# A change to a kernel

A Trainium2 kernel in raw Bass. Each change is traced through the code before it is run; then its result is given, and at the end why.

## The inputs

From the reference program:

~~~python
D_MODEL = 1024
BATCH = 1
SEQ = 512
DEPTH = 2
N_EVEN = (DEPTH + 1) // 2
N_ODD = DEPTH // 2
ALPHA = (2 * DEPTH) ** 0.25
BETA = (8 * DEPTH) ** -0.25
LN_EPS = 1e-5
SC_WIDTH = D_MODEL
SC_KERNEL = 3
SSM_INNER = D_MODEL
SSM_HEADDIM = 64
SSM_HEADS = SSM_INNER // SSM_HEADDIM
SSM_GROUPS = 2
SSM_STATE = 128
SSM_CONV = 4
SSM_CHUNK = 128
SSM_XBC = SSM_INNER + 2 * SSM_GROUPS * SSM_STATE
MIX0_IN = 3 * SC_WIDTH + SSM_INNER + SSM_XBC + SSM_HEADS
MIX0_OUT = SC_WIDTH + SSM_INNER
FOX_HEADS = 16
FOX_HEADDIM = D_MODEL // FOX_HEADS
FOX_WIDTH = FOX_HEADS * FOX_HEADDIM
FOX_IN = 3 * FOX_WIDTH + FOX_HEADS
FOX_BLOCK = 128
D_FF = 2816
FFN_KERNEL = 3
DEPTH_2 = 1
HEAD_DIM = 64
DIFF_HEADS = 8
DIFF_VDIM = 2 * HEAD_DIM
NSA_HEADS = 16
NSA_GROUPS = 4
NSA_HPG = NSA_HEADS // NSA_GROUPS
CMP_BLOCK = 32
CMP_STRIDE = 16
CMP_HIDDEN = 256
SEL_BLOCK = 64
SEL_TOP = 16
WINDOW = 512
FORCED_SCORE = 1e4
D_FF_2 = 4 * D_MODEL
ROPE_THETA = 10000.0
EPS = 1e-6
Q_BLOCK = 128
def setup_inputs(seed=0):
    out = dict(first_inputs(seed))
    for name, value in second_inputs(seed + 1).items():
        if name != "x":
            out[name + "_2"] = value
    return out
def setup_inputs(seed=0):
    import zlib
    import numpy as np
    out = dict(_drawn_inputs(seed))
    spreads = {}
    factors = {'ssm_conv_b': 5.913,
     'ssm_d': 2.97,
     'ssm_norm_g': 8.0,
     'ffn_conv_b': 8.0,
     'ln_mix_g_2': 3.545,
     'diff_q_norm_g_2': 6.493,
     'diff_k_norm_g_2': 6.451,
     'diff_lambda_q1_2': 7.604,
     'diff_lambda_k1_2': 6.443,
     'diff_lambda_q2_2': 3.028,
     'diff_subln_g_2': 7.355,
     'nsa_q_norm_g_2': 8.0,
     'nsa_k_norm_g_2': 8.0,
     'cmp_pos_k_2': 8.0,
     'cmp_pos_v_2': 3.751,
     'ln_mlp_g_2': 3.297}
    for name, (base, spread) in spreads.items():
        noise = np.random.default_rng([zlib.crc32(name.encode()), seed]).standard_normal(out[name].shape)
        drawn = base * np.exp(spread * noise) if base else spread * noise
        out[name] = __import__('jax').numpy.asarray(drawn.astype(out[name].dtype))
    for name, factor in factors.items():
        out[name] = (out[name] * factor).astype(out[name].dtype)
    return out
~~~

## The kernel

This version passes the check below. Parts that the changes do not touch are left out, as marked.

~~~python
import math
from collections import namedtuple
from contextlib import ExitStack
import numpy as np
import concourse.bass as bass
from concourse import mybir
F32, F32R, BF16 = mybir.dt.float32, mybir.dt.float32r, mybir.dt.bfloat16
ALU = mybir.AluOpType
ACT = mybir.ActivationFunctionType
AX = mybir.AxisListType.X
P = 128
SEQ, DM = 512, 1024
NC_ = SEQ // P
KT = DM // P
DEPTH = 2
ALPHA = (2 * DEPTH) ** 0.25
# ... lines 17 to 21 left out
FT = DFF // P
# ... lines 23 to 31 left out
def build(nc, A, out):
# ... lines 33 to 35 left out
    def place(name, shape, dt=F32, at=None):
        size = int(np.prod(shape[1:])) * (2 if dt == BF16 else 4)
        if at is None:
# ... lines 39 to 43 left out
    def sems(prefix, names):
        return namedtuple(prefix, names)(*[sem(f"{prefix}_{n}") for n in names.split()])
    def shared(prefix, names):
        return (namedtuple(prefix, names + " at"), namedtuple(prefix + "_at", names),
                {n: sem(f"{prefix}_{n}") for n in names.split()}, {n: 0 for n in names.split()})
# ... lines 49 to 55 left out
    WH = place("WH", [P, 2, 1024], F32R)
    WL = place("WL", [P, 2, 1024], F32R)
    X = place("X", [P, KT, SEQ])
# ... lines 59 to 91 left out
        return place(name, shape, dt, at=arena + int(kb * 1024))
    PS = ctx.enter_context(nc.psum_tensor("PS", [P, 8, 512], F32))
# ... lines 94 to 101 left out
    def hi(act, b, U, i, u):
        slot = u % 2
        act.wait_ge(raw_loaded[slot], 16 * ((b + u) // 2 + 2) + 8 * U * i)
        act.wait_ge(unit_done, b + u + 1 + U * i)
        act.activation(WH[:, slot, :], RAW[:, slot, :], ACT.Copy).then_inc(hi_ready, 1)
    def lo(dve, b, U, i, u):
        slot = u % 2
        dve.wait_ge(hi_ready, b + u + 3 + U * i)
        dve.tensor_tensor(WL[:, slot, :], RAW[:, slot, :], WH[:, slot, :], ALU.subtract).then_inc(lo_ready, 1)
    def mm3(pe, o, wh, wl, ah, al, first, last, rhs_is_weight=False):
        if rhs_is_weight:
            pe.matmul(o, ah, wh, start=first, stop=False)
            pe.matmul(o, al, wh, start=False, stop=False)
            return pe.matmul(o, ah, wl, start=False, stop=last)
        pe.matmul(o, wh, ah, start=first, stop=False)
        pe.matmul(o, wh, al, start=False, stop=False)
        return pe.matmul(o, wl, ah, start=False, stop=last)
    def at_start(i, u):
        return isinstance(i, int) and i == 0 and u == 0
    def unit_fm(pe, b, U, i, u, o, ah, al, tile_ready=None):
        slot = u % 2
        pe.wait_ge(lo_ready, b + u + 1 + U * i)
        for k in range(KT):
            if tile_ready is not None and at_start(i, u):
                tile_ready(k)
            last = mm3(pe, o, WH[:, slot, k * P:(k + 1) * P], WL[:, slot, k * P:(k + 1) * P],
                       ah[:, k, :], al(k) if callable(al) else al[:, k, :], k == 0, k == KT - 1)
        last.then_inc(unit_done, 1)
    early_s = shared("early", "half hi lo")
    ex, e0, e1, em = (turn(early_s, half=2, hi=2, lo=2) for _ in range(4))
    def early_hi(act, b, s):
        for u in range(2):
            act.wait_ge(raw_loaded[u], 16 * ((b + u) // 2 + 2))
            act.wait_ge(s.half, s.at.half + u + 1)
            act.activation(WH[:, u, 0:512], RAW[:, u, 0:512], ACT.Copy).then_inc(s.hi, 1)
    def rest_hi(act, b, u):
        act.wait_ge(unit_done, b + u + 1)
        act.activation(WH[:, u, 512:1024], RAW[:, u, 512:1024], ACT.Copy).then_inc(hi_ready, 1)
    def early_lo(dve, b, s):
        for u in range(2):
            dve.wait_ge(s.hi, s.at.hi + u + 1)
            dve.tensor_tensor(WL[:, u, 0:512], RAW[:, u, 0:512], WH[:, u, 0:512], ALU.subtract).then_inc(s.lo, 1)
    def rest_lo(dve, b, u):
        dve.wait_ge(hi_ready, b + u + 3)
        dve.tensor_tensor(WL[:, u, 512:1024], RAW[:, u, 512:1024], WH[:, u, 512:1024], ALU.subtract).then_inc(lo_ready, 1)
    def unit_halves(pe, b, u, o, ah, al, s):
        for k in range(KT):
            if k == 0:
                pe.wait_ge(s.lo, s.at.lo + u + 1)
            if k == 4:
                pe.wait_ge(lo_ready, b + u + 3)
            last = mm3(pe, o, WH[:, u, k * P:(k + 1) * P], WL[:, u, k * P:(k + 1) * P], ah[:, k, :],
                       al(k) if callable(al) else al[:, k, :], k == 0, k == KT - 1)
        last.then_inc(unit_done, 1)
    def unit_pair(pe, b, banks, tile_ready, ah=XH, al=XL, early=None):
        for k in range(KT):
            tile_ready(k)
            for u in range(2):
                if k == 0:
                    pe.wait_ge(lo_ready, b + u + 1)
                last = mm3(pe, banks[u], WH[:, u, k * P:(k + 1) * P], WL[:, u, k * P:(k + 1) * P],
                           ah[:, k, :], al(k) if callable(al) else al[:, k, :], k == 0, k == KT - 1)
                if k == 3 and early is not None:
# ... lines 165 to 167 left out
    def unit_tm(pe, b, U, i, u, banks, k0, before=None, tile_ready=None):
        slot = u % 2
        pe.wait_ge(lo_ready, b + u + 1 + U * i)
        for k in range(2):
            w = slice(k * 512, (k + 1) * 512)
            if tile_ready is not None:
                tile_ready(k0 + k)
            for c in range(NC_):
                if k0 + k == 0 and before is not None:
                    before(c)
                last = mm3(pe, banks(c), WH[:, slot, w], WL[:, slot, w],
# ... lines 179 to 256 left out
    def barrier(e, key, wait=True):
# ... lines 258 to 349 left out
    def setup_act(act):
        act.wait_ge(su.zero, 1)
        act.activation(NM[:, 0:1], EPS[:, 0:1], ACT.Copy)
        def tile(f):
            if f % 2:
                act.wait_ge(su.tr, f + 1)
                act.activation(XH[:, f, :], PS[:, 2 + f % 6, :], ACT.Copy).then_inc(su.hi, 1)
                act.activation(X[:, f, :], PS[:, 2 + f % 6, :], ACT.Copy).then_inc(su.eva, 1)
            else:
                act.wait_ge(su.evd, f // 2 + 1)
                act.activation(XH[:, f, :], X[:, f, :], ACT.Copy).then_inc(su.hi, 1)
        tile(0)
        tile(1)
        for u in range(2):
            act.wait_ge(raw_loaded[u], 16)
            act.wait_ge((su.r0, su.r1)[u], 16)
            act.activation(WH[:, u, :], RAW[:, u, :], ACT.Copy).then_inc(hi_ready, 1)
        for f in range(2, KT):
            tile(f)
        narrow_split_act(act)
    def setup_dve(dve):
        def out_of_psum(f):
            dve.wait_ge(su.tr, f + 1)
            dve.tensor_copy(X[:, f, :], PS[:, 2 + f % 6, :]).then_inc(su.evd, 1)
        def low(f):
            dve.wait_ge(su.hi, f + 1)
            if f % 2:
                dve.wait_ge(su.eva, f // 2 + 1)
            dve.tensor_tensor(XL[:, f, :], X[:, f, :], XH[:, f, :], ALU.subtract).then_inc(su.xl, 1)
        out_of_psum(0)
        out_of_psum(2)
        low(0)
        for u in range(2):
            dve.wait_ge(hi_ready, u + 1)
            dve.tensor_tensor(WL[:, u, :], RAW[:, u, :], WH[:, u, :], ALU.subtract).then_inc(lo_ready, 1)
        for f in range(1, KT):
            if f in (4, 6):
                out_of_psum(f)
            low(f)
        narrow_split_dve(dve)
    def params_pe(pe):
        pe.wait_ge(su.par, 16 * len(PARAM_ROWS))
        for g in range(5):
            last = pe.transpose(PS[:, 6 + g // 4, (g % 4) * P:(g % 4) * P + ROWS_OF[g]], PROW[0:ROWS_OF[g], g, :],
                                IDF[0:ROWS_OF[g], 0:ROWS_OF[g]])
        last.then_inc(su.tr, 1)
    def params_dve(dve):
        dve.wait_ge(su.tr, KT + 1)
        for g in range(5):
            dve.tensor_copy(PCOL[:, COL_OF[g]:COL_OF[g] + ROWS_OF[g]],
                            PS[:, 6 + g // 4, (g % 4) * P:(g % 4) * P + ROWS_OF[g]])
        dve.drain()
    def narrow_split_act(act):
        act.wait_ge(su.small, 48)
        act.activation(SW[0][0][:, :, :], SWR[:, :, 0:32], ACT.Copy).then_inc(su.sw, 1)
        act.activation(SW[1][0][:, :, :], SWR[:, :, 32:80], ACT.Copy).then_inc(su.sw, 1)
    def narrow_split_dve(dve):
        dve.wait_ge(su.sw, 2)
        dve.tensor_tensor(SW[0][1][:, :, :], SWR[:, :, 0:32], SW[0][0][:, :, :], ALU.subtract).then_inc(su.sw, 1)
        dve.tensor_tensor(SW[1][1][:, :, :], SWR[:, :, 32:80], SW[1][0][:, :, :], ALU.subtract).then_inc(su.sw, 1)
    YH = a_("YH", 0, [P, 16, SEQ], F32R)
    YL = a_("YL", 32, [P, 16, SEQ], F32R)
    XSF = a_("XSF", 64, [P, KT, SEQ])
    BF = a_("BF", 80, [P, 2, SEQ])
    CF = a_("CF", 84, [P, 2, SEQ])
    XP = a_("XP", 96, [P, 4, SEQ + 8])
    XQ = a_("XQ", 104.25, [P, 4, SEQ])
    ACST = a_("ACST", 116.25, [HEADS, SEQ])
    LT = a_("LT", 104, [P, 7, SEQ])
    SQ = (0, 1, 5, 6)
    norm_s = shared("norm", "res sum ev mean cent sq ssq var std dg bc tmp px hi xl")
    def norm_turn(xl=KT):
        return turn(norm_s, res=KT, sum=1, ev=2, mean=1, cent=KT, sq=KT, ssq=4, var=1, std=1, dg=1, bc=1, tmp=KT,
                    px=KT, hi=KT if xl else 0, xl=xl)
    def rms_turn(cent):
        return turn(norm_s, ev=1, cent=cent, sq=KT, ssq=4, var=1, std=1, dg=1, bc=1, tmp=KT, hi=KT, xl=KT)
    def normed(pe, s):
        return lambda k: pe.wait_ge(s.xl, s.at.xl + k + 1)
    FOLD = 1.0 / (64 * DM)
    def fold_pe(pe, bank, tile, ready, done, n=2):
        w = P // n
        for j in range(KT // n):
            ready(j)
            for hh in range(n):
                last = pe.matmul(PS[w * hh:w * hh + w, bank, :], ONES[:, 0:w], tile(n * j + hh), start=j == 0,
                                 stop=j == KT // n - 1)
            done(j, last)
# ... lines 437 to 447 stand in the diff
    def ssq_pe(pe, s, nth=1, bufs=SQ):
        fold_pe(pe, 0, lambda m: LT[:, bufs[m % len(bufs)], :], lambda j: pe.wait_ge(s.sq, s.at.sq + 2 * j + 2),
                lambda j, last: last.then_inc(s.ssq, 1))
        pe.wait_ge(s.ev, s.at.ev + nth)
        for c in range(NC_):
            last = pe.matmul(PS[:, 6, c:c + 1], LT[:, 2, c * P:(c + 1) * P], ONES[:, 0:1], start=True, stop=True)
        last.then_inc(s.var, 1)
        fill_pe(pe, 5)
        pe.wait_ge(s.dg, s.at.dg + 1)
        pe.matmul(PS[:, 7, :], ONES[:, :], LT[:, 4, :], start=True, stop=True).then_inc(s.bc, 1)
        fill_pe(pe, 8)
    def evac_act(act, s, bank, nth, scale=FOLD):
        act.activation(LT[:, 2, :], PS[:, bank, :], ACT.Copy, scale=scale).then_inc(s.ev, 1)
    def square_act(act, s, ready, nth, eps, bufs=SQ):
        n = len(bufs)
        for m in range(KT):
            ready(m)
            if m >= n:
                act.wait_ge(s.ssq, s.at.ssq + (m - n) // 2 + 1)
            act.activation(LT[:, bufs[m % n], :], X[:, m, :], ACT.Square).then_inc(s.sq, 1)
        act.wait_ge(s.ssq, s.at.ssq + 4)
        evac_act(act, s, 0, nth)
        act.wait_ge(s.var, s.at.var + 1)
# ... lines 471 to 480 stand in the diff
                act.wait_ge(s.tmp, s.at.tmp + m + 1)
                act.activation(XH[:, m, :], LT[:, SQ[m % 4], :], ACT.Identity, bias=PCOL[:, b + m:b + m + 1],
                               scale=PCOL[:, g + m:g + m + 1]).then_inc(s.hi, 1)
    def rstd_dve(dve, s):
        dve.wait_ge(s.std, s.at.std + 1)
        dve.reciprocal(LT[:, 3, 4:4 + NC_], LT[:, 3, 0:NC_])
        dve.drain()
# ... lines 488 to 498 stand in the diff
        dve.wait_ge(s.mean, s.at.mean + 1)
        for m in range(KT):
            dve.tensor_tensor(X[:, m, :], X[:, m, :], PS[:, 1, :], ALU.subtract).then_inc(s.cent, 1)
        rstd_dve(dve, s)
        for m in range(KT + 2):
            if m < KT:
                if m >= 4:
                    dve.wait_ge(s.px, s.at.px + m - 3)
                    if split:
                        dve.wait_ge(s.hi, s.at.hi + m - 3)
                dve.tensor_tensor(LT[:, SQ[m % 4], :], X[:, m, :], PS[:, 7, :], ALU.mult).then_inc(s.tmp, 1)
            if split and m >= 2:
                k = m - 2
                dve.wait_ge(s.px, s.at.px + k + 1)
                dve.wait_ge(s.hi, s.at.hi + k + 1)
                dve.tensor_tensor(XL[:, k, :], X[:, k, :], XH[:, k, :], ALU.subtract).then_inc(s.xl, 1)
    def ln_pool(pool, s, g, b):
        for m in range(KT):
            pool.wait_ge(s.tmp, s.at.tmp + m + 1)
            pool.tensor_scalar(X[:, m, :], LT[:, SQ[m % 4], :], PCOL[:, g + m:g + m + 1], PCOL[:, b + m:b + m + 1],
                               ALU.mult, ALU.add).then_inc(s.px, 1)
    def rms_act(act, s, g, ready, bufs=SQ):
        square_act(act, s, ready, 1, 1, bufs)
        for m in range(KT):
            act.wait_ge(s.tmp, s.at.tmp + m + 1)
            act.activation(XH[:, m, :], LT[:, SQ[m % 4], :], ACT.Copy, scale=PCOL[:, g + m:g + m + 1]).then_inc(s.hi, 1)
    def rms_dve(dve, s, g, bank_ready=None, after_res=None):
        if bank_ready is not None:
            for m in range(KT):
                bank_ready(dve, m)
                dve.tensor_tensor(X[:, m, :], X[:, m, :], PS[:, m, :], ALU.add).then_inc(s.cent, 1)
            after_res(dve)
        rstd_dve(dve, s)
        for m in range(KT + 2):
            if m < KT:
                dve.tensor_tensor(LT[:, SQ[m % 4], :], X[:, m, :], PS[:, 7, :], ALU.mult).then_inc(s.tmp, 1)
                dve.drain()
            if m >= 2:
                k = m - 2
                dve.wait_ge(s.hi, s.at.hi + k + 1)
                dve.scalar_tensor_tensor(out=XL[:, k, :], in0=LT[:, SQ[k % 4], :], scalar=PCOL[:, g + k:g + k + 1],
                                         in1=XH[:, k, :], op0=ALU.mult, op1=ALU.subtract).then_inc(s.xl, 1)
    tail_s = shared("tail", "bank")
    def tail_of(name):
        return (name, turn(tail_s, bank=6))
    def bank_ready(tail):
        name, s = tail
        def wait(e, m):
            if m % 4 == 3:
                e.wait_ge(unit_done, first[name] + size[name][0] * size[name][1] - (m == 3))
            else:
                e.wait_ge(s.bank, s.at.bank + m // 4 * 3 + m % 4 + 1)
        return wait
    def split_tail(fn, e, name):
        def body(i):
            for u in range(2):
                if not (isinstance(i, int) and 2 * i + u == 2 * size[name][1] - 1):
                    ring_step(fn, e, name, i, u)
# ... lines 557 to 569 stand in the diff
                        arrives(u, 2 * i + k)
                    for m in range(4):
                        w = slice(k * 512 + m * P, k * 512 + (m + 1) * P)
# ... lines 573 to 579 stand in the diff
            if behind is not None and at_start(i, 0):
                pe.wait_ge(stage_end, 4 * passed["pe"])
        loop(pe, name, body, peel=1 if arrives is None else n - 1, peel_last=True)
    def split_only(fn, e, name):
        def body(i):
            for u in range(size[name][0]):
                ring_step(fn, e, name, i, u)
        loop(e, name, body)
    FH = a_("FH", 0, [P, FT, SEQ], F32R)
    FL = a_("FL", 44, [P, FT, SEQ], F32R)
    UP = a_("UP", 88, [P, 4, SEQ + 8])
    UT = a_("UT", 97, [P, 4, SEQ])
    FY = a_("FY", 105, [P, 2, SEQ])
    ffn_s = shared("ffn", "copied conv silu y hi")
    def ffn_turn():
        return turn(ffn_s, copied=4 + 2 * FT, conv=4 + 2 * FT, silu=2 + FT, y=FT, hi=2 + FT)
    def ffn_up_pe(pe, l, s, tile_ready, es):
        name = f"up{l}"
        def body(i):
            if at_start(i, 0):
                unit_pair(pe, first[name], (PS[:, 0, :], PS[:, 1, :]), tile_ready, early=es)
                for u in range(2):
                    pe.wait_ge(s.copied, s.at.copied + u + 3)
                    unit_halves(pe, first[name], u, PS[:, 2 + u, :], XH, XL, es)
                return
            for u in range(4):
                if not at_start(i, 0):
                    pe.wait_ge(s.copied, s.at.copied + 4 * i + u + 1)
                unit_fm(pe, first[name], 4, i, u, PS[:, u, :], XH, XL)
        loop(pe, name, body, peel=1)
    def ffn_up_act(act, l, s):
        name = f"up{l}"
        act.drain().then_inc(s.copied, 4)
        act.drain().then_inc(s.silu, 2)
        act.drain().then_inc(s.hi, 2)
        def body(i):
            for u in range(4):
                if isinstance(i, int) and u < 2:
                    rest_hi(act, first[name], u)
                else:
                    ring_step(hi, act, name, i, u)
                act.wait_ge(s.conv, s.at.conv + 4 * i + u + 1)
                act.activation(UP[:, u, 2:2 + SEQ], PS[:, u, :], ACT.Copy).then_inc(s.copied, 1)
                if u % 2:
                    jj = u // 2
                    act.wait_ge(s.conv, s.at.conv + 4 * i + u + 5)
                    act.activation(UT[:, u, :], UT[:, u, :], ACT.Silu).then_inc(s.silu, 1)
                    act.wait_ge(s.y, s.at.y + 2 * i + jj + 1)
                    act.activation(FH[:, ds(2 * i + jj, 1), :], FY[:, jj:jj + 1, :], ACT.Copy).then_inc(s.hi, 1)
        loop(act, name, body, peel=1)
    def ffn_up_dve(dve, l, s):
        name = f"up{l}"
        dve.memset(UP[:, :, 0:2], 0.0)
        dve.drain().then_inc(s.conv, 4)
        def body(i):
            for u in range(4):
                if isinstance(i, int) and u < 2:
                    rest_lo(dve, first[name], u)
                else:
                    ring_step(lo, dve, name, i, u)
                jj = u // 2
                j = 2 * i + jj
                col = C_FW + l * 132 + (u % 2) * FT + j
                dve.wait_ge(s.copied, s.at.copied + 4 * i + u + 5)
                tap = [PCOL[:, ds(col + 44 * t, 1)] for t in range(3)]
                bias = PCOL[:, ds(C_FB + l * 44 + (u % 2) * FT + j, 1)]
                dve.tensor_scalar(UT[:, u, :], UP[:, u, 0:SEQ], tap[0], bias, ALU.mult, ALU.add)
                dve.drain()
                dve.scalar_tensor_tensor(out=UT[:, u, :], in0=UP[:, u, 1:1 + SEQ], scalar=tap[1],
                                         in1=UT[:, u, :], op0=ALU.mult, op1=ALU.add)
                dve.drain()
                dve.scalar_tensor_tensor(out=UT[:, u, :], in0=UP[:, u, 2:2 + SEQ], scalar=tap[2],
                                         in1=UT[:, u, :], op0=ALU.mult, op1=ALU.add).then_inc(s.conv, 1)
                if u % 2:
# ... lines 654 to 656 left out
                    dve.tensor_tensor(FL[:, ds(j, 1), :], FY[:, jj:jj + 1, :], FH[:, ds(j, 1), :], ALU.subtract)
# ... lines 658 to 680 left out
    def narrow_fm_pe(pe, s, bank, sw, c0, c1):
        for k in range(KT):
            last = mm3(pe, PS[0:c1 - c0, bank, :], sw[0][:, k, c0:c1], sw[1][:, k, c0:c1], XH[:, k, :], XL[:, k, :],
                       k == 0, k == KT - 1)
        last.then_inc(s.fm, 1)
    def narrow_turn_pe(pe, s, bank, n, buf):
        pe.wait_ge(s.copied, s.at.copied + 1)
        for c in range(NC_):
            last = pe.transpose(PS[:, bank + 1, c * n:(c + 1) * n], buf[0:n, c * P:(c + 1) * P], IDF[0:n, 0:n])
        return last
    def narrow_pe(pe, s, bank, sw, c0, c1, buf):
        narrow_fm_pe(pe, s, bank, sw, c0, c1)
        return narrow_turn_pe(pe, s, bank, c1 - c0, buf)
    def narrow_dve(dve, s, bank, n, buf):
        dve.wait_ge(s.fm, s.at.fm + 1)
        dve.tensor_copy(buf[0:n, :], PS[0:n, bank, :]).then_inc(s.copied, 1)
# ... lines 697 to 770 left out
    def xbc_dve(dve):
# ... lines 772 to 774 left out
        for n in range(12):
            if n < 2:
                rest_lo(dve, first["xbc"], n)
            else:
                lo(dve, first["xbc"], 4, n // 4, n % 4)
# ... lines 780 to 837 left out
    ga = sems("ga", "copied ch y hi lo")
    zg = sems("zg", "silu u")
    gn = [turn(norm_s, ev=1, sq=4, ssq=2, var=1, std=1, dg=1, bc=1, tmp=4, hi=4, xl=4) for _ in range(GROUPS)]
    def mixer_unit_pe(pe, n):
# ... lines 842 to 855 left out
        else:
            half, i = divmod(n - N_GATE - N_Z, 4)
            if i == 0 and half == 0:
                pe.wait_ge(ga.hi, KT)
                pe.wait_ge(ga.lo, KT)
# ... lines 861 to 863 left out
            slot = i % 2
            pe.wait_ge(lo_ready, first["out0a"] + 4 * half + i + 1)
            for k in range(2):
                for m in range(4):
                    w = slice(k * 512 + m * P, k * 512 + (m + 1) * P)
                    last = mm3(pe, PS[:, 4 * half + m, :], WH[:, slot, w], WL[:, slot, w], YH[:, 2 * i + k, :],
# ... lines 870 to 1059 left out
    def mixer_dve(dve):
        dve.memset(CHP[:, 0:2], 0.0)
        dve.wait_ge(sd.exps, 1)
        for n in range(N_GATE + N_Z + N_OUT):
            z = n - N_GATE
            if n and n % 3 == 0 and n <= N_GATE:
                j = n // 3 - 1
                dve.wait_ge(ga.hi, j + 1)
                dve.tensor_tensor(YL[:, j, :], CY[:, :], YH[:, j, :], ALU.subtract).then_inc(ga.lo, 1)
# ... lines 1069 to 1118 left out
            mixer_stream(lo, dve, n)
# ... lines 1120 to 1143 left out
    def tm_pe(pe, name, s, behind=None, tile_ready=None, ahead_of=None):
        for q in range(size[name][1]):
            def free(c):
                if q >= 2 or behind == "tm":
                    pe.wait_ge(s.left, s.at.left + 4 * (q - 2) + c + 1)
                elif q == 0 and behind == "fm":
                    pe.wait_ge(s.left, s.at.left)
            for u in range(4):
                if ahead_of is not None:
# ... lines 1153 to 1159 left out
    def tm_act(act, name, s, dst, beside=None):
        for q in range(size[name][1]):
            for u in range(4):
                ring_step(hi, act, name, q, u)
                if beside is not None:
# ... lines 1165 to 1167 left out
    def foxqk_pe(pe):
        name, s = "foxqk", fq
        def body(i):
            if at_start(i, 0):
# ... lines 1172 to 1178 left out
            if at_start(i, 0):
# ... lines 1180 to 1192 left out
        chunk, at = PTAT[b]
# ... lines 1194 to 1200 left out
    def pair_scores_pe(pe, s, t, sub, query, key, bias=None):
# ... lines 1202 to 1207 left out
        for qb, c0 in SUBS[sub]:
            n = (qb + 1) * P
            if bias is not None:
# ... lines 1211 to 1231 left out
        for hh, b, at in CHUNKS[chunk]:
# ... lines 1233 to 1245 left out
    def pair_pe(pe, s, n, Px, PTx, query, key, value, bias=None, first_values=None, per_out=1, begun=0, first_turn=None):
        for t in range(n + 2):
# ... lines 1248 to 1251 left out
            if t >= 2:
# ... lines 1253 to 1256 left out
                if k % per_out == 0 and first_values is not None:
                    first_values(pe, o)
                pair_values_pe(pe, s, k, k % per_out == 0 and first_values is None, PTx, value)
            if t == 1 and first_turn is not None:
# ... lines 1261 to 1346 left out
    def pair_pool(pool, s, n, Px, gate=None):
        for t in range(n):
            for sub in range(3):
                pool.wait_ge(s.rw, s.at.rw + 3 * t + sub + 1)
                for qb, _ in SUBS[sub]:
                    for hh in range(2):
                        col = 8 * (t % 2) + NMCOL[qb] + hh
                        p = Px[:, t % 2, hh, POFF[qb]:POFF[qb] + (qb + 1) * P]
                        pool.tensor_scalar(p, p, RW[:, col:col + 1], 1.0 if gate is None else gate(t, hh, qb),
# ... lines 1356 to 1393 left out
    def foxqk_stage_dve(dve):
        def body(i):
            for u in range(2):
                ring_step(lo, dve, "foxqk", i, u)
# ... lines 1398 to 1439 left out
    def foxv_stage_dve(dve):
# ... lines 1441 to 1455 left out
        for n in range(8):
            ring_step(lo, dve, "foxv", n // 4, n % 4)
# ... lines 1458 to 1543 left out
    def dleft_of(e, bank, body):
        e.wait_ge(ld.left, ld.at.left + 4 * body + bank + 1)
    def dturn_pe(pe, tiles, bank):
        for k in tiles:
            src, f = (TQ, k) if k < KT else (TK, k - KT)
            for c in range(NC_):
                last = pe.transpose(PS[:, bank + f % 4, c * P:(c + 1) * P], src[:, c, f * P:(f + 1) * P], IDF[:, :])
            last.then_inc(rd.tr, 1)
    def dturned_act(act, tiles, bank):
        for k in tiles:
            dst, f, scale = (DQF, k, SCALE) if k < KT else (DKF, k - KT, 1.0)
            act.wait_ge(rd.tr, rd.at.tr + k + 1)
            act.activation(dst[:, f, :], PS[:, bank + f % 4, :], ACT.Copy, scale=scale).then_inc(rd.ev, 1)
# ... lines 1557 to 1624 left out
    def dproj_dve(dve):
        for n in range(24):
            lo(dve, bd, 0, 0, n)
# ... lines 1628 to 1656 left out
        for b, at in DCHUNKS[chunk]:
# ... lines 1658 to 1790 left out
    sp2 = sems("sp2", "tr hi lo")
# ... lines 1792 to 1795 left out
    def left_of(e, bank, body):
        e.wait_ge(lf.left, lf.at.left + 4 * body + bank + 1)
# ... lines 1798 to 1805 left out
    BODY = (0, 4, 0, 0, 4)
    HID = (PS[:, 0, 0:2 * P], PS[:, 2, 0:2 * P])
    CMPH = TINY[:, 256:512]
    def split_pe(pe, tiles):
        for f in tiles:
            if f < 4:
                left_of(pe, f, 1)
            else:
                pe.wait_ge(sp2.lo, f - 3)
# ... lines 1815 to 1843 left out
    def query_turn_pe(pe, tiles, bank):
        for f in tiles:
            for c in range(NC_):
                last = pe.transpose(PS[:, bank + f % 4, c * P:(c + 1) * P], TQ[:, c, f * P:(f + 1) * P], IDF[:, :])
# ... lines 1848 to 1867 left out
    def mix2_unit_pe(pe, n):
        if n < GA or GB <= n < GC:
            body, u = (n // 4, n % 4) if n < GA else (3 + (n - GB) // 4, n % 4)
            bank = BODY[body]
# ... lines 1872 to 1881 left out
            unit_tm(pe, b2, 0, 0, n, lambda c: PS[:, bank + c, :], 2 * u, before)
        elif n < GB:
            jj, gate = divmod(n - GA, 2)
            bank = 4 + 2 * (jj % 2) + gate
            if jj >= 2 and gate == 0:
                pe.wait_ge(gd.y, jj - 1)
            if n == GA:
                pe.wait_ge(sp2.lo, KT)
            unit_fm(pe, b2, 0, 0, n, PS[:, bank, :], *((XH, XL) if gate else (YDH, YDL)))
# ... lines 1891 to 1965 left out
    def tm_out_act(act, body, dst):
        bank = BODY[body]
        for c in range(NC_):
            for d, c0, c1 in dst:
                last = act.activation(d[:, c, :] if d is not TQ else TQ[:, c, 512 * (body - 1):512 * body],
                                      PS[:, bank + c, c0:c1], ACT.Copy)
            last.then_inc(lf.left, 1)
    def cmp_shift_act(act, n, groups):
        for g in groups:
            half, bank = slice((g % 2) * HD, (g % 2 + 1) * HD), 2 * n + g // 2
            act.activation(KC2[0:HD, g, :], PS[half, bank, :], ACT.Copy)
            act.activation(KC2[HD:P, g, 0:SEQ - 1], PS[half, bank, 1:SEQ], ACT.Copy)
# ... lines 1978 to 1981 left out
    def query_act(act, tiles, bank):
        for f in tiles:
            act.wait_ge(rq.tr, rq.at.tr + f + 1)
            act.activation(QF[:, f, :], PS[:, bank + f % 4, :], ACT.Copy, scale=SCALE).then_inc(rq.ev, 1)
# ... lines 1986 to 2186 left out
    def mix2_dve(dve):
        for n in range(STEPS2):
            lo(dve, b2, 0, 0, n)
# ... lines 2190 to 2203 left out
            elif 8 <= n <= 11:
                for f in ((0, 1, 2), (3, 4, 5), (6, 7), ())[n - 8]:
                    dve.wait_ge(sp2.hi, f + 1)
                    dve.scalar_tensor_tensor(out=YDL[:, f, :], in0=PS[:, 4 + f % 4, :], scalar=PCOL[:, C_SUB:C_SUB + 1],
                                             in1=YDH[:, f, :], op0=ALU.mult, op1=ALU.subtract).then_inc(sp2.lo, 1)
# ... lines 2209 to 2313 left out
    mg = sems("mg", "free y hi lo")
# ... lines 2315 to 2331 left out
    def merge_dve(dve):
        early_lo(dve, first["merge"], em)
        for jj in range(KT):
            if jj < 2:
                rest_lo(dve, first["merge"], jj)
            else:
                lo(dve, first["merge"], 0, 0, jj)
            dve.wait_ge(unit_done, first["merge"] + jj + 1)
            dve.tensor_tensor(MT[:, jj % 2, :], SGN[:, jj, :], PS[:, jj, :], ALU.mult).then_inc(mg.free, 1)
            dve.drain()
            dve.tensor_tensor(MT[:, jj % 2, :], MT[:, jj % 2, :], GD[:, jj, :], ALU.add).then_inc(mg.y, 1)
            dve.wait_ge(mg.hi, jj + 1)
            dve.tensor_tensor(MXL[:, jj, :], MT[:, jj % 2, :], MXH[:, jj, :], ALU.subtract).then_inc(mg.lo, 1)
    MH = a_("MH", 0, [P, 16, SEQ], F32R)
    ML = a_("ML", 32, [P, 16, SEQ], F32R)
    RL = a_("RL", 64, [P, 4, SEQ])
    up_s = shared("up", "relu y hi")
    def mlp_up(name, s, add=None, after=None, turn_pe=None, turned_act=None, behind=None):
        pe_behind, act_behind, dve_behind = behind or (None, None, None)
        def f_pe(pe):
            if add is not None:
                pe.wait_ge(rl.px, rl.at.px + 2)
            def body(i):
                for u in range(2):
                    if after is None or not (isinstance(i, int) and i == 0):
                        pe.wait_ge(s.relu, s.at.relu + 2 * i + u + 1)
                    unit_fm(pe, first[name], 2, i, u, PS[:, u, :], XH, XL,
                            None if after is None else lambda k: pe.wait_ge(after[0], after[1] + k + 1))
                    if turn_pe is not None and isinstance(i, int):
                        turn_pe(pe, 2 * i + u)
                    if pe_behind is not None and isinstance(i, int):
                        pe_behind(pe, 2 * i + u)
            loop(pe, name, body, peel=5 if turn_pe is not None else 2 if behind is not None else 0)
        def f_act(act):
            act.drain().then_inc(s.relu, 2)
            def body(i):
                for u in range(2):
                    ring_step(hi, act, name, i, u)
                    act.wait_ge(unit_done, first[name] + 2 * i + u + 1)
                    act.wait_ge(s.y, s.at.y + 2 * i + u + 1)
                    act.activation(RL[:, u, :], PS[:, u, :], ACT.Relu).then_inc(s.relu, 1)
                    act.wait_ge(s.y, s.at.y + 2 * i + u + 3)
                    act.activation(MH[:, ds(2 * i + u, 1), :], RL[:, 2 + u:3 + u, :], ACT.Copy).then_inc(s.hi, 1)
                    if turned_act is not None and isinstance(i, int):
                        turned_act(act, 2 * i + u)
                    if act_behind is not None and isinstance(i, int):
                        act_behind(act, 2 * i + u)
            loop(act, name, body, peel=5 if turned_act is not None else 2 if behind is not None else 0)
        def f_dve(dve):
            dve.drain().then_inc(s.y, 2)
            if add is not None:
                add_banks(dve, add)
            def body(i):
                for u in range(2):
                    ring_step(lo, dve, name, i, u)
                    dve.wait_ge(s.relu, s.at.relu + 2 * i + u + 3)
                    dve.tensor_tensor(RL[:, 2 + u, :], RL[:, u, :], RL[:, u, :], ALU.mult).then_inc(s.y, 1)
                    dve.wait_ge(s.hi, s.at.hi + 2 * i + u + 1)
                    dve.tensor_tensor(ML[:, ds(2 * i + u, 1), :], RL[:, 2 + u:3 + u, :], MH[:, ds(2 * i + u, 1), :],
                                      ALU.subtract)
                    dve.drain()
                    if dve_behind is not None and isinstance(i, int):
                        dve_behind(dve, 2 * i + u)
            loop(dve, name, body, peel=2 if behind is not None else 0)
        return f_pe, f_act, f_dve, None
    def add_banks(dve, done):
        dve.wait_ge(rl.tmp, rl.at.tmp + 1)
        for m in range(0, KT, 2):
            for k in (m, m + 1):
                dve.tensor_tensor(LT[:, SQ[k % 4], :], PS[:, k, :], LT[:, MUL, :], ALU.mult).then_inc(rl.px, 1)
            dve.drain()
            for k in (m, m + 1):
                dve.tensor_tensor(X[:, k, :], X[:, k, :], LT[:, SQ[k % 4], :], ALU.add).then_inc(done, 1)
    n0, n1, n2, n3 = (norm_turn(xl=n) for n in (KT, KT, KT, 0))
    f0, f1 = ffn_turn(), ffn_turn()
    ua, ub = (turn(up_s, relu=2 + 16, y=2 + 16, hi=16) for _ in range(2))
    fin = sems("fin", "half tr ev tail out st")
    OT = a_("OT", 72, [P, NC_, DM])
    r0 = rms_turn(0)
# ... lines 2411 to 2428 stand in the diff
    def down1_norms(behind):
# ... lines 2430 to 2445 stand in the diff
    BY_TOKEN, MUL = 3, 4
    def out2_norm():
        name = "out2"
        tail = tail_of(name)
        ready = bank_ready(tail)
        g = C_ML2
        def f_pe(pe):
            def arrives(u, k):
                if u == 0:
                    pe.wait_ge(mg.lo, k + 1)
                elif k == 0:
                    pe.wait_ge(mg.free, KT)
            kmajor_pe(pe, name, MXH, MXL, None, tail, True, arrives)
        def all_but_two(fn, e):
            def body(i):
                for u in range(2):
                    if not (isinstance(i, int) and i == size[name][1] - 1):
                        ring_step(fn, e, name, i, u)
            loop(e, name, body, peel_last=True)
        def gain_act(act, tiles):
            for m in tiles:
                act.wait_ge(rl.cent, rl.at.cent + m + 1)
                act.activation(XH[:, m, :], X[:, m, :], ACT.Copy, scale=PCOL[:, g + m:g + m + 1]).then_inc(rl.hi, 1)
        def f_act(act):
            all_but_two(hi, act)
            ring_step(hi, act, name, size[name][1] - 1, 0)
            gain_act(act, range(0, 7))
            ring_step(hi, act, name, size[name][1] - 1, 1)
            gain_act(act, range(7, KT))
            for m in range(KT):
                act.activation(SQM[:, m, :], X[:, m, :], ACT.Square).then_inc(rl.sq, 1)
        def low_dve(dve, tiles):
            for m in tiles:
                dve.wait_ge(rl.hi, rl.at.hi + m + 1)
                dve.scalar_tensor_tensor(out=XL[:, m, :], in0=X[:, m, :], scalar=PCOL[:, g + m:g + m + 1],
                                         in1=XH[:, m, :], op0=ALU.mult, op1=ALU.subtract).then_inc(rl.xl, 1)
        def add_dve(dve, tiles):
            for m in tiles:
                ready(dve, m)
                dve.tensor_tensor(X[:, m, :], X[:, m, :], PS[:, m, :], ALU.add).then_inc(rl.cent, 1)
        def f_dve(dve):
            all_but_two(lo, dve)
            add_dve(dve, range(0, 4))
            ring_step(lo, dve, name, size[name][1] - 1, 0)
            low_dve(dve, range(0, 3))
            add_dve(dve, range(4, KT))
            low_dve(dve, range(3, KT))
            ring_step(lo, dve, name, size[name][1] - 1, 1)
        return f_pe, f_act, f_dve, None, AHEAD
    def square_sum_pe(pe, n):
        if n == 1:
            def summed(j, last):
                if j == 1:
                    last.then_inc(rl.ssq, 1)
            fold_pe(pe, 4, lambda m: SQM[:, m, :], lambda j: pe.wait_ge(rl.sq, rl.at.sq + 4 * j + 4), summed, 4)
        elif n == 2:
            pe.wait_ge(rl.ev, rl.at.ev + 1)
            for c in range(NC_):
                last = pe.matmul(PS[:, 6, c:c + 1], LT[:, 2, c * P:(c + 1) * P], ONES[:, 0:1], start=True, stop=True)
            last.then_inc(rl.var, 1)
        elif n == 3:
            pe.wait_ge(rl.dg, rl.at.dg + 1)
            for c in range(NC_):
                last = pe.matmul(PS[:, 7, c * P:(c + 1) * P], ONES[:, :], LT[:, 5, c * P:(c + 1) * P], start=True, stop=True)
            last.then_inc(rl.bc, 1)
    def square_sum_act(act, n):
        if n == 1:
            act.wait_ge(rl.ssq, rl.at.ssq + 1)
            act.activation(LT[:, 2, :], PS[:, 4, :], ACT.Copy, scale=2 * FOLD).then_inc(rl.ev, 1)
        elif n == 3:
            act.wait_ge(rl.bc, rl.at.bc + 1)
            act.activation(LT[:, MUL, :], PS[:, 7, :], ACT.Copy).then_inc(rl.tmp, 1)
# ... lines 2518 to 2527 left out
    def residual_turn_pe(pe, n):
# ... lines 2529 to 2534 left out
        for c in range(NC_):
            last = pe.transpose(PS[:, 2 + f % 2, c * P:(c + 1) * P], X[:, f, c * P:(c + 1) * P], IDF[:, :])
# ... lines 2537 to 2544 left out
    def last_down_pe(pe):
# ... lines 2546 to 2548 left out
        def body(i):
            for u in range(2):
                pe.wait_ge(lo_ready, first[name] + u + 1 + 2 * i)
                for k in range(2):
                    for c in range(NC_):
                        w = slice(k * 512, (k + 1) * 512)
                        t = slice(c * P, (c + 1) * P)
                        begin = i == 0 and k == 0
                        end = i == n - 1 and k == 1
                        last = mm3(pe, PS[:, 4 * u + c, :], WH[:, u, w], WL[:, u, w], MH[:, 2 * i + k, t],
                                   ML[:, 2 * i + k, t], begin, end, rhs_is_weight=True)
                        if end and u == 1 and c < 3:
                            last.then_inc(fin.tail, 1)
# ... lines 2562 to 2566 left out
    def last_down_dve(dve):
        name = "mdnb"
        split_only(lo, dve, name)
        for u in range(2):
            for c in range(NC_):
                if u == 0 and c == 0:
                    dve.wait_ge(unit_done, first[name] + 15)
                elif u == 1 and c < 3:
                    dve.wait_ge(fin.tail, c + 1)
# ... lines 2576 to 2580 left out
    def stages(e, kind):
        fns = STAGES[kind]
        for k, fn in enumerate(fns):
            if fn is not None:
                fn(e)
            barrier(e, kind, wait=not (plan[k][-1] == ALL or kind == "pe" and plan[k][-1] == AHEAD))
    plan = [
# ... lines 2588 to 2590 left out
        with_norm("out0b", YH[:, 8:16, :], YL[:, 8:16, :], n0, C_LMG, C_LMB, fresh=False,
# ... lines 2592 to 2594 left out
        with_norm("down0", FH, FL, n1, C_LFG, C_LFB, (f0.copied, f0.at.copied + 4 + 2 * FT)),
# ... lines 2596 to 2608 left out
        mlp_up("mupa", ua, after=(rl.xl, rl.at.xl), behind=(square_sum_pe, square_sum_act, square_sum_dve)) + (AHEAD,),
        (lambda e: kmajor_pe(e, "mdna", MH, ML, (ua.relu, ua.at.relu + 2 + 16)), lambda e: split_only(hi, e, "mdna"),
         lambda e: split_only(lo, e, "mdna"), None),
# ... lines 2612 to 2617 left out
    def _(sp):
        x_part(sp, 0, 0, su.xa)
        for name, U, bodies, src in STREAM:
            b = first[name]
            def body(i):
                for u in range(U):
                    slot = u % 2
# ... lines 2625 to 2635 left out
                    dst = RAW[:, slot, :].rearrange("p (k c) -> p k c", k=s.shape[1])
                    sp.dma_start(dst, s).then_inc(raw_loaded[slot], 16)
# ... lines 2638 to 2691 left out
~~~

## The check

Each version is built for the chip and then run in the instruction-level simulator with its race detector on. The run must end, and the outputs must be finite and agree with the reference within bounds. A version can fail by a data race, a semaphore race, a deadlock, NaN or inf, wrong values, a read of memory that it has not written, or a refusal by the build. The simulator fills memory that was never written with NaN and refuses most reads of bytes that still belong to an earlier tile.

## Change 1, to the kernel above

~~~diff
--- before.py
+++ after.py
@@ -437,11 +437,11 @@
     def fill_pe(pe, n):
         for _ in range(n):
             pe.matmul(PS[:, 5, :], WH[:, 0, 0:P], WH[:, 0, 512:1024], start=True, stop=True)
-    def ln_pe(pe, s):
+    def ln_pe(pe, s, bank=0):
         def summed(j, last):
             if j == 1:
                 last.then_inc(s.sum, 1)
-        fold_pe(pe, 0, lambda m: X[:, m, :], lambda j: pe.wait_ge(s.res, s.at.res + 4 * j + 4), summed, 4)
+        fold_pe(pe, bank, lambda m: X[:, m, :], lambda j: pe.wait_ge(s.res, s.at.res + 4 * j + 4), summed, 4)
         pe.wait_ge(s.ev, s.at.ev + 1)
         pe.matmul(PS[:, 1, :], ONES[:, :], LT[:, 2, :], start=True, stop=True).then_inc(s.mean, 1)
         ssq_pe(pe, s, 2)
@@ -471,10 +471,10 @@
         act.activation(LT[:, 3, 0:NC_], PS[:, 6, 0:NC_], ACT.Sqrt, bias=EPS[:, eps:eps + 1]).then_inc(s.std, 1)
     def root_table_act(act):
         act.activation(LT[:, 3, 8:9], EPS[:, 0:1], ACT.Sqrt)
-    def ln_act(act, s, g, b, split=True):
+    def ln_act(act, s, g, b, split=True, bank=0):
         root_table_act(act)
         act.wait_ge(s.sum, s.at.sum + 1)
-        evac_act(act, s, 0, 1, 2 * FOLD)
+        evac_act(act, s, bank, 1, 2 * FOLD)
         square_act(act, s, lambda m: act.wait_ge(s.cent, s.at.cent + m + 1), 2, 0)
         if split:
             for m in range(KT):
@@ -488,11 +488,11 @@
         dve.tensor_tensor(LT[:, 4, :].rearrange("p (c t) -> p c t", c=NC_), IDF[:, :].unsqueeze(1).to_broadcast([P, NC_, P]),
                           LT[:, 3, 4:4 + NC_].unsqueeze(2).to_broadcast([P, NC_, P]), ALU.mult).then_inc(s.dg, 1)
         dve.wait_ge(s.bc, s.at.bc + 1)
-    def ln_dve(dve, s, g, b, split=True, bank_ready=None, after_res=None):
+    def ln_dve(dve, s, g, b, split=True, bank_ready=None, after_res=None, bank=0):
         for m in range(KT):
             if bank_ready is not None:
                 bank_ready(dve, m)
-            dve.scalar_tensor_tensor(out=X[:, m, :], in0=X[:, m, :], scalar=ALPHA, in1=PS[:, m, :],
+            dve.scalar_tensor_tensor(out=X[:, m, :], in0=X[:, m, :], scalar=ALPHA, in1=PS[:, (m + bank) % KT, :],
                                      op0=ALU.mult, op1=ALU.add).then_inc(s.res, 1)
         if after_res is not None:
             after_res(dve)
@@ -557,13 +557,15 @@
         loop(e, name, body, peel_last=True)
     def last_step(fn, name):
         return lambda e: ring_step(fn, e, name, size[name][1] - 1, 1)
-    def kmajor_pe(pe, name, ah, al, behind=None, tail=None, fresh=True, arrives=None):
+    def kmajor_pe(pe, name, ah, al, behind=None, tail=None, fresh=True, arrives=None, bank=0):
         U, n = size[name]
-        if behind is not None:
+        if behind is not None and bank == 0:
             pe.wait_ge(*behind)
         def body(i):
             for u in range(2):
                 slot = u % 2
+                if behind is not None and bank and at_start(i, u - 1):
+                    pe.wait_ge(*behind)
                 pe.wait_ge(lo_ready, first[name] + u + 1 + 2 * i)
                 for k in range(2):
                     if arrives is not None:
@@ -573,7 +575,7 @@
                         a = (flat(ah[:, ds(2 * i + k, 1), :]), flat(al[:, ds(2 * i + k, 1), :]))
                         begin = fresh and isinstance(i, int) and i == 0 and k == 0
                         end = isinstance(i, int) and i == n - 1 and k == 1
-                        last = mm3(pe, PS[:, 4 * u + m, :], WH[:, slot, w], WL[:, slot, w], *a, begin, end)
+                        last = mm3(pe, PS[:, (4 * u + m + bank) % KT, :], WH[:, slot, w], WL[:, slot, w], *a, begin, end)
                         if end and tail is not None and m < 3:
                             last.then_inc(tail[1].bank, 1)
                 last.then_inc(unit_done, 1)
@@ -2411,18 +2413,19 @@
     rl = turn(norm_s, cent=KT, sq=KT, ssq=1, ev=1, var=1, dg=1, bc=1, tmp=1, px=KT, hi=KT, xl=KT)
     def with_norm(name, ah, al, n, g, b, behind=None, fresh=True, nxt=None):
         tail = tail_of(name)
+        bank = 4 if behind is not None else 0
         def f_pe(pe):
-            kmajor_pe(pe, name, ah, al, behind, tail, fresh)
-            ln_pe(pe, n)
+            kmajor_pe(pe, name, ah, al, behind, tail, fresh, None, bank)
+            ln_pe(pe, n, bank)
         def f_act(act):
             split_only(hi, act, name)
-            ln_act(act, n, g, b)
+            ln_act(act, n, g, b, True, bank)
             if nxt is not None:
                 act.activation(LT[:, 3, 9:10], EPS[:, 0:1], ACT.Silu)
                 early_hi(act, first[nxt[0]], nxt[1])
         def f_dve(dve):
             split_tail(lo, dve, name)
-            ln_dve(dve, n, g, b, True, bank_ready(tail), last_step(lo, name))
+            ln_dve(dve, n, g, b, True, bank_ready(tail), last_step(lo, name), bank)
             if nxt is not None:
                 early_lo(dve, first[nxt[0]], nxt[1])
         return f_pe, f_act, f_dve, (lambda pool: ln_pool(pool, n, g, b)), AHEAD
@@ -2430,16 +2433,16 @@
         name, n, r, g, b = "down1", n3, r0, C_LFG + 8, C_LFB + 8
         tail = tail_of(name)
         def f_pe(pe):
-            kmajor_pe(pe, name, FH, FL, behind, tail)
-            ln_pe(pe, n)
+            kmajor_pe(pe, name, FH, FL, behind, tail, True, None, 4)
+            ln_pe(pe, n, 4)
             ssq_pe(pe, r, 1, (2, 3, 4))
         def f_act(act):
             split_only(hi, act, name)
-            ln_act(act, n, g, b, False)
+            ln_act(act, n, g, b, False, 4)
             rms_act(act, r, C_MG2, lambda m: act.wait_ge(n.px, n.at.px + m + 1), (2, 3, 4))
         def f_dve(dve):
             split_tail(lo, dve, name)
-            ln_dve(dve, n, g, b, False, bank_ready(tail), last_step(lo, name))
+            ln_dve(dve, n, g, b, False, bank_ready(tail), last_step(lo, name), 4)
             rms_dve(dve, r, C_MG2)
         return f_pe, f_act, f_dve, (lambda pool: ln_pool(pool, n, g, b)), AHEAD
     SQM = a_("SQM", 80, [P, KT, SEQ])
~~~

### Trace

1. Hunks in order.
 - `ln_pe` gains `bank`; its first `fold_pe` writes `PS[:, bank, :]`.
 - `ln_act` gains `bank`; `evac_act` reads that bank.
 - `ln_dve` gains `bank`; its residual add reads `PS[:, (m + bank) % KT, :]`.
 - `kmajor_pe` gains `bank`. With a nonzero bank, the `behind` wait moves from the top to just before u=1 of body 0, and the output bank becomes `(4 * u + m + bank) % KT`.
 - `with_norm` sets bank 4 when `behind` is given and passes it to PE, ACT and DVE.
 - `down1_norms` passes 4 everywhere.

2. Argument positions. `kmajor_pe(pe, name, ah, al, behind, tail, fresh, None, bank)` matches `behind, tail, fresh, arrives, bank`. `ln_act(act, n, g, b, True, bank)` fills `split` and `bank`. `ln_dve(..., True, bank_ready(tail), last_step(lo, name), bank)` fills `split, bank_ready, after_res, bank`. In `down1_norms`, `True, None, 4` and `False, 4` line up as well. `out0b`, as far as its call is printed, gives no `behind` on its visible line; line 2589 onward is partly left out. `mdna` passes `behind` with bank 0 and keeps the top wait. `out2` passes `arrives` with bank 0 and is unchanged.

3. Bank map for down0, KT=8, bank=4. For u=0, m=0..3 the bank is 4,5,6,7. For u=1 it is (4+m+4)%8 = 0,1,2,3. Feature tile t=4u+m sits in bank (t+4)%8. The reader takes tile m from `(m + bank) % KT`: tile 0 from 4, tile 3 from 7, tile 4 from 0, tile 7 from 3. Writer and reader agree, and each bank holds a single group, so `begin` at i=0, k=0 clears only its own bits.

4. Is the moved wait reached exactly once? `at_start(i, u - 1)` needs an integer i equal to 0 and u-1 equal to 0, so u=1. At u=0 the argument is -1 and it is false. With `arrives` None the loop peels one body, so i=0 is an integer there. In a looped body, a register i makes it false. The wait `copied >= at + 4 + 2 * FT` = at+48 therefore comes once, before the first write to banks 0..3.

5. What did that wait protect? up0 writes banks 0..3 only: `unit_pair` 0 and 1, `unit_halves` `2 + u`, then `PS[:, u, :]`. ACT reads them in `act.activation(UP[:, u, 2:2 + SEQ], PS[:, u, :], ACT.Copy).then_inc(s.copied, 1)`. The drain gives 4 and 44 units give 44, total 48, so at u=1 every read is complete. The u=0 matmuls go to banks 4..7 while ACT may still read banks 2 and 3; the Trainium skill's PSUM page says different banks do not collide. That side holds.

6. Who last used banks 4..7 before u=0 of down0? The norm of out0b: DVE read 4 to 7 in the residual add, PE wrote 5, 6 and 7, ACT read 6 for the root, and DVE read 7 in the `s.tmp` multiplies. up0's first pair takes `tile_ready(k)` for k 0..7. For `normed` that is a wait on `s.xl`; DVE issues the last `xl` after all eight `tmp` reads, and `tmp` itself follows `std`, hence the read of bank 6. Whether up0 is handed `normed` is in a line left out, but the pair must wait for XL somehow, since its operands are XH and XL. PE against its own `fill_pe` is in order, per the skill's TensorE page.

7. Are the operands ready without the early wait? Body 0, u=0 reads `ah[:, ds(2 * i + k, 1), :]`, that is tiles 0 and 1 of FH and FL, and slot 0 of the weights. The ring is two units ahead: `hi` at step u waits `unit_done >= b+u+1` and refills that slot for unit b+u+2, and `lo` waits `hi_ready >= b+u+3`. So the two down0 weight units are made in the last two steps of up0, before the final FH/FL tiles exist. Can PE then read tiles not yet written? Only tiles 0 and 1 are read, and those come from up0's body 0, at j = 2*0+jj.

 up0 has 44 units in 11 bodies; the weights for down0 unit 0 come at u=2 of body 10. On DVE, the FL writes of body 0 precede that `lo` by ten bodies with drains between. On ACT, the FH copies of body 0 precede the matching `hi`, whose increment `lo` waits on. `pe.wait_ge(lo_ready, first[name] + u + 1 + 2 * i)` therefore covers both.

8. u=1 of body 0 reads the same tiles 0 and 1. After body 0 stands `if behind is not None and at_start(i, 0): pe.wait_ge(stage_end, 4 * passed["pe"])`, untouched, so body 1 (tiles 2 and 3) and body 10 (tiles 20 and 21) start after the other engines left up0. The last FH and FL writes remain fenced.

9. Could earlier progress hang or confuse a semaphore? u=0 may finish and raise `unit_done` before `copied` is full. ACT's and DVE's waits on `unit_done` are thresholds, met no later than before. PE's wait at u=1 needs ACT to make its last `copied` copy of up0; for that ACT and DVE need only up0 units already issued, and weights through slots already freed. Nothing in up0 waits on down0 unit 1. No cycle.

10. Tail. At i=n-1, k=1, u=0 gives `tail.bank` 1..3 and u=1 gives 4..6, with `unit_done` closing m=3 of each. `bank_ready` for m=0 waits bank at+1, now physical bank 4, and for m=3 `unit_done` minus one, bank 7. Meanwhile PE writes banks 0..3. For m=4 the wait is at+4, bank 0. Logical numbering is unaffected by rotation.

11. The first fold. `fold_pe(pe, bank, ...)` at j=0 waits `res` at+4: DVE has read banks 4..7. It then writes bank 4 while DVE reads banks 0..3 for m=4..7. Had it stayed on bank 0, it would have overwritten tile 4 unread; bank 4 closes that. j=1 waits at+8, then `sum`; ACT's `evac_act(act, s, bank, 1, 2 * FOLD)` reads bank 4 after `sum`. The mean matmul to bank 1 waits `ev`, which follows `sum` and so all eight `res`. `ssq_pe` writes bank 0 only after `sq`, and 6, 5, 7 later still. `square_act` then calls `evac_act(act, s, 0, nth)`, matching `ssq_pe`'s bank 0.

12. down1: `behind` is passed by a left-out line; the same trace applies if it is `f1.copied`. Its second `ssq_pe(pe, r, 1, (2, 3, 4))` uses banks 0, 5, 6 and 7, after the first norm. Another `with_norm` with a `behind` after the attention stage may stand in lines 2596 to 2608; whether its predecessor uses banks 4..7 cannot be read here.

13. Weighing. No printed line breaks. The riskiest new access is u=0 of body 0 writing banks 4..7 and reading FH/FL tiles 0 and 1 without `behind`; the `lo_ready` wait closes the operands, up0's use of banks 0..3 alone closes the banks. The residue is a possible data race in an unseen `with_norm` call. The forecast is a pass.

Verdict before the run: it passes the check (chance of passing: 87 in 100).

### Result

The version passed the check. It also gave the right result on a Trainium2 chip.

## Why change 1 passed

A near version failed with a data race:

~~~text
PsumBankConflict: PSUM bank conflict (core 0): PE WRITE(PS) and the earlier Activation READ(PS) both use PSUM bank 3, partitions 0-31, and nothing orders them: the earlier instruction is Activation instruction #385 and engine PE is only synchronized with Activation instructions through #384.
Prior Instruction I-2349 : ACT Activation wait:S[ffn_conv]>=R[Activation_tmp_2346] out=[dt.float32@UP_95_set+1562:[[2080, 128], [1, 512]]] in=[dt.float32@PS_set+1536:[[4096, 128], [1, 512]], 0, 1, 0] func=ActivationFunctionType.Copy  update:S[ffn_copied]++1
[cut]
~~~

From that version to this one:

~~~diff
--- before.py
+++ after.py
@@ -565,4 +565,6 @@
             for u in range(2):
                 slot = u % 2
+                if behind is not None and bank and at_start(i, u - 1):
+                    pe.wait_ge(*behind)
                 pe.wait_ge(lo_ready, first[name] + u + 1 + 2 * i)
                 for k in range(2):
~~~

The riskiest point is the tail of `up0`. ACT still runs `act.activation(UP[:, u, 2:2 + SEQ], PS[:, u, :], ACT.Copy)` on banks 0 to 3 while PE may enter the next `kmajor_pe`. With `bank=4`, u=0 writes `(4 * u + m + bank) % KT` = 4 to 7, disjoint from those reads. u=1 writes 0 to 3, and there `if behind is not None and bank and at_start(i, u - 1): pe.wait_ge(*behind)` holds PE until `copied` reaches 4 + 2 * FT = 48 above its base: 4 from the drain and 44 copies.

The near version differs only by lacking those two lines. Its message names a PE write and an ACT read of bank 3. The ACT input offset 1536 is 3 * 512, and the output offset 1562 is 3 * 520 + 2, so the reader is the u=3 copy into `UP`. The part of the message shown gives no instruction id for the PE writer; it is likely u=1, m=3, as (4 + 3 + 4) % 8 = 3. Which `up` stage it was is not printed.

The deciding rule is in the message and in the Trainium skill's page on PSUM: two engines on one bank and quadrant need an order, while different banks do not collide. Rotation stays consistent elsewhere: `(m + bank) % KT` reads what PE wrote, and the first fold uses bank 4, read by then.

The trace in hindsight. The forecast was right. Steps 4 and 5 decided it: the wait fires once, at u=1 of body 0, with value 48, before the first write to banks 0 to 3; the near run confirms that the read of bank 3 needs it. Step 11 closes the fold: tiles 0 to 3 sit in banks 4 to 7, so bank 4 is free at `res` + 4.

Step 6 rested on an unprinted `tile_ready`, step 8 on `stage_end` and `passed`, whose definitions are left out, and step 12 on the unprinted `down1` argument and any further `with_norm` call. The pass settles these doubts for the simulator's checker; the stated chip run shows a right result there too.

To carry over. When a matmul stage's PSUM banks are rotated so that it can start before the previous stage's evacuation ends, list which banks the earlier engine still reads, and check that the wait moved inward stands before the first write to each of them. Check too that every reader and the scratch bank of the following reduction rotate with it.
